# SSD stage: computing the decay matrix and output decay from a padded scratch table of cumulative sums, with some per-task work issued earlier

A Trainium2 kernel in Tile, reviewed for correctness before it was run.

## The reference

~~~python
import math
import jax, jax.numpy as jnp
from jax import lax
import numpy as np
D_MODEL = 1024
BATCH = 1
SEQ = 1024
DEPTH = 2
DEC_BATCH = 1
DEC_SEQ = 64
PAST_LEN = 2048
CHUNK = 64
N_A = DEPTH // 2
N_B = DEPTH - N_A
EPS = 1e-6
D_INNER = 2 * D_MODEL
SSM_HEAD_DIM = 64
SSM_HEADS = D_INNER // SSM_HEAD_DIM
SSM_GROUPS = 4
HEADS_PER_GROUP = SSM_HEADS // SSM_GROUPS
SSM_STATE = 128
CONV_W = 4
CONV_DIM = D_INNER + 2 * SSM_GROUPS * SSM_STATE
IN_PROJ = D_INNER + CONV_DIM + SSM_HEADS
ATT_HEAD_DIM = 64
ATT_HEADS = D_MODEL // ATT_HEAD_DIM
ATT_DIM = ATT_HEADS * ATT_HEAD_DIM
BAND_CHUNKS = 8
BAND_PAST = BAND_CHUNKS * CHUNK
REL_CLIP = 256
FFN_HIDDEN = ((8 * D_MODEL + 3 * 256 - 1) // (3 * 256)) * 256
kernel_name = 'hybrid_ssd_chunkband_stream_step'
def rmsnorm(x, w):
    xf = x.astype(jnp.float32)
    y = xf * lax.rsqrt(jnp.mean(xf * xf, axis=-1, keepdims=True) + EPS)
    return (y * w.astype(jnp.float32)).astype(x.dtype)
def swiglu(u, w_in, w_out):
    g, up = jnp.split(u @ w_in, 2, axis=-1)
    return (jax.nn.silu(g) * up) @ w_out
def ssd_scan(x, dt, A, Bm, Cm, h0):
    b, L = x.shape[:2]
    Q = CHUNK if L % CHUNK == 0 else L
    nc = L // Q
    G, J, P, N = SSM_GROUPS, HEADS_PER_GROUP, SSM_HEAD_DIM, SSM_STATE
    xd = (x * dt[..., None]).reshape(b, nc, Q, G, J, P)
    Bc = Bm.reshape(b, nc, Q, G, N)
    Cc = Cm.reshape(b, nc, Q, G, N)
    dA = jnp.moveaxis((dt * A).reshape(b, nc, Q, G, J), 2, -1)
    Acs = jnp.cumsum(dA, axis=-1)
    causal = jnp.tril(jnp.ones((Q, Q), dtype=bool))
    Lm = jnp.exp(jnp.where(causal, Acs[..., :, None] - Acs[..., None, :], -jnp.inf))
    CB = jnp.einsum('bcqgn,bcsgn->bcgqs', Cc, Bc)
    y_diag = jnp.einsum('bcgjqs,bcsgjp->bcqgjp', CB[:, :, :, None] * Lm, xd)
    decay_to_end = jnp.moveaxis(jnp.exp(Acs[..., -1:] - Acs), -1, 2)
    chunk_states = jnp.einsum('bcsgn,bcsgjp->cbgjpn', Bc, xd * decay_to_end[..., None])
    chunk_decay = jnp.moveaxis(jnp.exp(Acs[..., -1]), 1, 0)
    def step(h, inp):
        s, d = inp
        return h * d[..., None, None] + s, h
    h_final, h_prev = lax.scan(step, h0.reshape(b, G, J, P, N), (chunk_states, chunk_decay))
    y_off = jnp.einsum('bcqgn,cbgjpn->bcqgjp', Cc, h_prev) * jnp.moveaxis(jnp.exp(Acs), -1, 2)[..., None]
    y = (y_diag + y_off).reshape(b, L, SSM_HEADS, P)
    return y, h_final.reshape(b, SSM_HEADS, P, N)
def ssd_mixer(u, h0, conv_prev, w_in, conv_w, conv_b, dt_bias, A_log, D_skip, gnorm_w, w_out):
    b, L, _ = u.shape
    zxbcdt = u @ w_in
    z = zxbcdt[..., :D_INNER]
    xbc = zxbcdt[..., D_INNER:D_INNER + CONV_DIM]
    dt_raw = zxbcdt[..., D_INNER + CONV_DIM:]
    padded = jnp.concatenate([conv_prev.astype(xbc.dtype), xbc], axis=1)
    conv = conv_b
    for k in range(CONV_W):
        conv = conv + padded[:, k:k + L] * conv_w[k]
    new_conv = padded[:, L:]
    xbc = jax.nn.silu(conv).astype(jnp.float32)
    xs = xbc[..., :D_INNER].reshape(b, L, SSM_HEADS, SSM_HEAD_DIM)
    Bm = xbc[..., D_INNER:D_INNER + SSM_GROUPS * SSM_STATE].reshape(b, L, SSM_GROUPS, SSM_STATE)
    Cm = xbc[..., D_INNER + SSM_GROUPS * SSM_STATE:].reshape(b, L, SSM_GROUPS, SSM_STATE)
    dt = jax.nn.softplus(dt_raw.astype(jnp.float32) + dt_bias.astype(jnp.float32))
    A = -jnp.exp(A_log.astype(jnp.float32))
    y, h_final = ssd_scan(xs, dt, A, Bm, Cm, h0.astype(jnp.float32))
    y = y + xs * D_skip.astype(jnp.float32)[:, None]
    y = y.reshape(b, L, D_INNER) * jax.nn.silu(z.astype(jnp.float32))
    yg = y.reshape(b, L, SSM_GROUPS, D_INNER // SSM_GROUPS)
    yg = yg * lax.rsqrt(jnp.mean(yg * yg, axis=-1, keepdims=True) + EPS)
    y = (yg.reshape(b, L, D_INNER) * gnorm_w.astype(jnp.float32)).astype(u.dtype)
    return y @ w_out, h_final.astype(u.dtype), new_conv
def shared_kv(x, kv_norm_w, w_kv):
    b, L, _ = x.shape
    kv = (rmsnorm(x, kv_norm_w) @ w_kv).reshape(b, L, 2, ATT_HEADS, ATT_HEAD_DIM)
    return kv[:, :, 0], kv[:, :, 1]
def band_attend(q, k, v, qpos, kpos, rel_bias):
    dist = jnp.clip(qpos[:, None] - kpos[None, :], -REL_CLIP, REL_CLIP) + REL_CLIP
    bias = rel_bias[:, dist].astype(jnp.float32)
    qc = qpos // CHUNK
    kc = kpos // CHUNK
    valid = (kpos[None, :] >= 0) & (kc[None, :] <= qc[:, None]) & (kc[None, :] >= qc[:, None] - BAND_CHUNKS)
    s = jnp.einsum('bqhd,bkhd->bhqk', q, k).astype(jnp.float32) * (ATT_HEAD_DIM ** -0.5) + bias
    s = jnp.where(valid, s, -jnp.inf)
    p = jax.nn.softmax(s, axis=-1).astype(v.dtype)
    return jnp.einsum('bhqk,bkhd->bqhd', p, v)
def prompt_band_attention(q, k, v, rel_bias):
    b, L = q.shape[:2]
    nc = L // CHUNK
    band = BAND_PAST + CHUNK
    pad = jnp.zeros((b, BAND_PAST, ATT_HEADS, ATT_HEAD_DIM), k.dtype)
    kp = jnp.concatenate([pad, k], axis=1)
    vp = jnp.concatenate([pad, v], axis=1)
    def one_chunk(c):
        start = c * CHUNK
        qc = lax.dynamic_slice_in_dim(q, start, CHUNK, axis=1)
        kc = lax.dynamic_slice_in_dim(kp, start, band, axis=1)
        vc = lax.dynamic_slice_in_dim(vp, start, band, axis=1)
        qpos = start + jnp.arange(CHUNK)
        kpos = start - BAND_PAST + jnp.arange(band)
        return band_attend(qc, kc, vc, qpos, kpos, rel_bias)
    out = lax.map(one_chunk, jnp.arange(nc))
    return jnp.moveaxis(out, 0, 1).reshape(b, L, ATT_DIM)
def sample_band_attention(q, k_new, v_new, k_cache, v_cache, rel_bias):
    b, L = q.shape[:2]
    R = k_cache.shape[1]
    k = jnp.concatenate([k_cache.astype(k_new.dtype), k_new], axis=1)
    v = jnp.concatenate([v_cache.astype(v_new.dtype), v_new], axis=1)
    qpos = PAST_LEN + jnp.arange(L)
    kpos = jnp.concatenate([PAST_LEN - R + jnp.arange(R), PAST_LEN + jnp.arange(L)])
    return band_attend(q, k, v, qpos, kpos, rel_bias).reshape(b, L, ATT_DIM)
def setup_inputs(seed: int = 0) -> dict:
    key = jax.random.key(seed)
    ks = jax.random.split(key, 24)
    f32 = jnp.float32
    def nrm(k, shape, scale):
        return scale * jax.random.normal(k, shape, f32)
    cache_rows = min(BAND_PAST, PAST_LEN)
    dt0 = jnp.exp(jax.random.uniform(ks[10], (N_A, SSM_HEADS), f32, math.log(1e-3), math.log(1e-1)))
    dt_bias = dt0 + jnp.log(-jnp.expm1(-dt0))
    A_log = jnp.log(jax.random.uniform(ks[11], (N_A, SSM_HEADS), f32, 1.0, 16.0))
    return {
        'x_prompt': nrm(ks[0], (BATCH, SEQ, D_MODEL), 1.0),
        'x_sample': nrm(ks[1], (DEC_BATCH, DEC_SEQ, D_MODEL), 1.0),
        'state_ssm': nrm(ks[2], (N_A, DEC_BATCH, SSM_HEADS, SSM_HEAD_DIM, SSM_STATE), 0.5),
        'state_conv': nrm(ks[3], (N_A, DEC_BATCH, CONV_W - 1, CONV_DIM), 1.0),
        'cache_k': nrm(ks[4], (DEC_BATCH, cache_rows, ATT_HEADS, ATT_HEAD_DIM), 1.0),
        'cache_v': nrm(ks[5], (DEC_BATCH, cache_rows, ATT_HEADS, ATT_HEAD_DIM), 1.0),
        'norm_w': 1.0 + nrm(ks[6], (DEPTH, 4, D_MODEL), 0.05),
        'ssm_w_in': nrm(ks[7], (N_A, D_MODEL, IN_PROJ), D_MODEL ** -0.5),
        'ssm_conv_w': nrm(ks[8], (N_A, CONV_W, CONV_DIM), CONV_W ** -0.5),
        'ssm_conv_b': nrm(ks[9], (N_A, CONV_DIM), 0.02),
        'ssm_dt_bias': dt_bias,
        'ssm_A_log': A_log,
        'ssm_D': 1.0 + nrm(ks[12], (N_A, SSM_HEADS), 0.1),
        'ssm_norm_w': 1.0 + nrm(ks[13], (N_A, D_INNER), 0.05),
        'ssm_w_out': nrm(ks[14], (N_A, D_INNER, D_MODEL), D_INNER ** -0.5),
        'kv_norm_w': 1.0 + nrm(ks[15], (D_MODEL,), 0.05),
        'w_kv': nrm(ks[16], (D_MODEL, 2 * ATT_DIM), D_MODEL ** -0.5),
        'attn_w_q': nrm(ks[17], (N_B, D_MODEL, ATT_DIM), D_MODEL ** -0.5),
        'attn_rel_bias': nrm(ks[18], (N_B, ATT_HEADS, 2 * REL_CLIP + 1), 0.3),
        'attn_w_o': nrm(ks[19], (N_B, ATT_DIM, D_MODEL), ATT_DIM ** -0.5),
        'ffn_w_in': nrm(ks[20], (DEPTH, D_MODEL, 2 * FFN_HIDDEN), D_MODEL ** -0.5),
        'ffn_w_out': nrm(ks[21], (DEPTH, FFN_HIDDEN, D_MODEL), FFN_HIDDEN ** -0.5),
    }
def reference(x_prompt, x_sample, state_ssm, state_conv, cache_k, cache_v, norm_w,
              ssm_w_in, ssm_conv_w, ssm_conv_b, ssm_dt_bias, ssm_A_log, ssm_D, ssm_norm_w, ssm_w_out,
              kv_norm_w, w_kv, attn_w_q, attn_rel_bias, attn_w_o, ffn_w_in, ffn_w_out):
    xp, xs = x_prompt, x_sample
    bp, bs = xp.shape[0], xs.shape[0]
    ssm_p, conv_p, ssm_s, conv_s = [], [], [], []
    kp = vp = ks = vs = None
    for layer in range(DEPTH):
        nw = norm_w[layer]
        if layer < N_A:
            a = layer
            params = (ssm_w_in[a], ssm_conv_w[a], ssm_conv_b[a], ssm_dt_bias[a], ssm_A_log[a],
                      ssm_D[a], ssm_norm_w[a], ssm_w_out[a])
            h0 = jnp.zeros((bp, SSM_HEADS, SSM_HEAD_DIM, SSM_STATE), jnp.float32)
            c0 = jnp.zeros((bp, CONV_W - 1, CONV_DIM), xp.dtype)
            mp, hp_new, cp_new = ssd_mixer(rmsnorm(xp, nw[0]), h0, c0, *params)
            ms, hs_new, cs_new = ssd_mixer(rmsnorm(xs, nw[0]), state_ssm[a], state_conv[a], *params)
            ssm_p.append(hp_new)
            conv_p.append(cp_new)
            ssm_s.append(hs_new)
            conv_s.append(cs_new)
        else:
            if layer == N_A:
                kp, vp = shared_kv(xp, kv_norm_w, w_kv)
                ks, vs = shared_kv(xs, kv_norm_w, w_kv)
            i = layer - N_A
            qp = (rmsnorm(xp, nw[0]) @ attn_w_q[i]).reshape(bp, -1, ATT_HEADS, ATT_HEAD_DIM)
            qs = (rmsnorm(xs, nw[0]) @ attn_w_q[i]).reshape(bs, -1, ATT_HEADS, ATT_HEAD_DIM)
            mp = prompt_band_attention(qp, kp, vp, attn_rel_bias[i]) @ attn_w_o[i]
            ms = sample_band_attention(qs, ks, vs, cache_k, cache_v, attn_rel_bias[i]) @ attn_w_o[i]
        xp = xp + rmsnorm(mp, nw[1])
        xs = xs + rmsnorm(ms, nw[1])
        xp = xp + rmsnorm(swiglu(rmsnorm(xp, nw[2]), ffn_w_in[layer], ffn_w_out[layer]), nw[3])
        xs = xs + rmsnorm(swiglu(rmsnorm(xs, nw[2]), ffn_w_in[layer], ffn_w_out[layer]), nw[3])
    rows_p = min(BAND_PAST, xp.shape[1])
    return (xp, xs, jnp.stack(ssm_p), jnp.stack(conv_p), kp[:, -rows_p:], vp[:, -rows_p:],
            jnp.stack(ssm_s), jnp.stack(conv_s), ks, vs)
_drawn_inputs = setup_inputs
def setup_inputs(seed=0):
    import zlib
    import numpy as np
    out = dict(_drawn_inputs(seed))
    spreads = {}
    factors = {}
    for name, (base, spread) in spreads.items():
        noise = np.random.default_rng([zlib.crc32(name.encode()), seed]).standard_normal(out[name].shape)
        drawn = base * np.exp(spread * noise) if base else spread * noise
        out[name] = __import__('jax').numpy.asarray(drawn.astype(out[name].dtype))
    for name, factor in factors.items():
        out[name] = (out[name] * factor).astype(out[name].dtype)
    return out
~~~

## The kernel before

This version produced NaN or inf:

~~~text
NonfiniteError: dt.float32@MT_991_set:[[768, 128], [1, 128]]_acted has 715 nonfinite elements, 4.364013671875%
~~~

Parts that the change does not touch are left out, as marked.

~~~python
from contextlib import ExitStack
import concourse.bass as bass
import concourse.tile as tile
from concourse import mybir
from concourse.masks import make_identity
from concourse._compat import with_exitstack
F32 = mybir.dt.float32
F32R = mybir.dt.float32r
I32 = mybir.dt.int32
AF = mybir.ActivationFunctionType
ALU = mybir.AluOpType
PSUM = bass.MemoryType.PSUM
DRAM = bass.MemoryType.DRAM
P = 128
D = 1024
KD = D // P
TP = 1024
TS = 64
T = TP + TS
SL = [(0, 384), (384, 384), (768, 320)]
NSL = len(SL)
QS = [(0, 256), (256, 256), (512, 288), (800, 288)]
BO, BN = (0, 512), (512, 576)
NCH = 9
CHL = [128] * 8 + [64]
HEADS = 32
XT = 16
NG = 4
FT = 22
AH = 16
WIN = 640
PAST = 512
EPS = 1e-6
GAP_A, GAP_B = 1.8, 1.2
RB_WAIT = 4.8
CHW = ((13.1, 8.8, 18.0), (7.5, 6.0, 20.5)), ((9.0, 5.2, 15.0), (10.5, 8.0, 21.0))
AT_W1, AT_W2 = 6.0, 2.5
SSD_GAP, SSD_D = 4.4, 6.5
ST_W, ST_RB = (6.5, 22.0, 22.0), (6.0, 1.0, 1.0)
TB_W, TB_V = 1.0, 14.0
ES = 0.5, 0.5, 0.0
OS = 1.9, 1.4
EP_W, ER_W, EQ_W = (9.4, 9.4, 2.2), (8.9, 8.9, 3.3), (11.0, 11.0)
HIP = 3000
BYP = 0, 0, 800, 800
CHP, OPP = ((300, 1500), (1500, 1500)), ((0, 1200), (1200, 1200))
LDP, ENP, ATP = 1500, (0, 0, 1500), 1000
RWP = 3000, 0, 0
KBUF = 5
RAWB, HLB, SGB = 2, 3, 5
NR, NRX = 16, 13
PGS = (0,), (1,), (2,), (3,), (4,), (5,)
NB0 = 6
BIG, TOP = 1e30, 3e38
NACC = 3
RL, RP = 0.274060676, (-5.145514965, 10.804858208, -11.997578621, 8.987062454)
LP = (
# ... lines 58 to 60 left out
MMR = 2360.0
C_NW = 0
C_KVW = 64
C_CW = 72
C_CB = 168
C_GN = 192
C_D = 208
NPC = 224
def nwc(layer, i):
    return C_NW + (layer * 4 + i) * 8
class Stream:
    def __init__(self):
        self.t = 0.0
        self.tasks = []
    def spawn(self, gen, delay=0.0):
        self.tasks.append([self.t + delay, None, gen])
    def _step(self, task):
# ... lines 78 to 106 left out
class Ring:
# ... lines 108 to 112 left out
    def get(self):
        assert self.free(), self.tag
        self.live += 1
        return self.pool.tile(self.shape, self.dtype, tag=self.tag, bufs=self.bufs, name=self.tag)
# ... lines 117 to 124 left out
class Cells:
# ... lines 126 to 129 left out
    def room(self, k):
        have = self.left()
        for r, m in self.rings:
            have += min(m, r.bufs - r.live) * (r.shape[1] // self.n)
        return have >= k
    def get(self):
# ... lines 136 to 168 left out
class Weights:
# ... lines 170 to 212 left out
    def pair(self, it):
        r0, r1 = it["raw"]
        b11, b21, b12, b22 = r0[:, :512], r0[:, 512:], r1[:, :512], r1[:, 512:]
        if "T" not in it:
# ... lines 217 to 219 left out
            g = self.nc.gpsimd.tensor_tensor
            g(ta[:, 512:], b22, b12, op=ALU.subtract)
            g(tb[:, :512], b12, b11, op=ALU.subtract)
            return True
        ta, tb = it["T"]
# ... lines 225 to 234 left out
        if "sums" not in it:
            v = self.nc.vector.tensor_tensor
            with self.tc.high_priority(self.pri):
                v(ta[:, :512], ta[:, 512:], b11, op=ALU.add)
                v(tb[:, 512:], b21, ta[:, :512], op=ALU.subtract)
            it["of"][0].put()
            it["sums"] = True
# ... lines 242 to 253 left out
    def part(self, it, key, ring, v, eng=None):
# ... lines 255 to 259 left out
        if it.get("acc"):
            with self.tc.high_priority(self.pri):
                self.nc.scalar.copy(h, v)
                self.nc.scalar.activation(lo, h, AF.Copy, scale=-1.0)
            self.nc.gpsimd.dma_start(lo, it["src"][0], accum_op=ALU.add)
            it[key] = h, lo
            return
        with self.tc.high_priority(self.pri):
            self.nc.scalar.copy(h, v)
            (eng or self.eng or self.nc.vector).tensor_tensor(lo, v, h, op=ALU.subtract)
        it[key] = h, lo
    def scaled(self, it, r):
        self.used.append(self.hl)
        t = self.hl.get()
        for k in range(KD):
            sl, c = slice(k * P, (k + 1) * P), it["kscale"][:, k:k + 1]
            self.nc.scalar.activation(t[:, 0, sl], r[:, sl], AF.Copy, scale=c)
        for k in range(KD):
            sl, c = slice(k * P, (k + 1) * P), it["kscale"][:, k:k + 1]
            self.nc.vector.scalar_tensor_tensor(t[:, 1, sl], r[:, sl], c, t[:, 0, sl], op0=ALU.mult, op1=ALU.subtract)
        it["w"] = t[:, 0, :], t[:, 1, :]
    def get(self):
# ... lines 282 to 288 left out
PRODS = [
# ... lines 290 to 297 left out
):
    nc = tc.nc
    V, A, G, PE = nc.vector, nc.scalar, nc.gpsimd, nc.tensor
    ctx.enter_context(tc.manual_schedule(engines={mybir.EngineType.PE}))
    st = Stream()
    def pool(es, name, bufs=1, **kw):
        return es.enter_context(tc.tile_pool(reuse_waits="tile", name=name, bufs=bufs, **kw))
    cp = pool(ctx, "cp")
    dr = ctx.enter_context(tc.tile_pool(name="dr", bufs=1, space=DRAM))
# ... lines 307 to 311 left out
    ident = cp.tile([P, P], F32, name="ident")
    make_identity(nc, ident)
    ones = cp.tile([P, P], F32, name="ones")
    G.memset(ones, 1.0)
    pcs = cp.tile([P, NPC], F32, name="pcs")
    A.activation(ones[:, 0:1], ones[:, 0:1], AF.Square)
    idle = pax.tile([P, 512], F32, tag="ax", name="idle")
    for _ in range(17):
        PE.matmul(idle[:, :P], ones, ones, start=True, stop=True)
    rst = cp.tile([P, NCH, NG], F32, name="rst")
    x1d = dr.tile([P, KD, T], F32, name="x1d")
    x2d = dr.tile([P, KD, T], F32, name="x2d")
    x3d = dr.tile([P, KD, T], F32, name="x3d")
    yd_ = dr.tile([P, XT, T], F32, name="yscr")
    ac_ = dr.tile([HEADS, T], F32, name="ascr")
    od_ = dr.tile([P, KD, T], F32, name="oscr")
    hd_ = [dr.tile([P, FT, T], F32, name=f"hscr{i}") for i in range(2)]
    xTv = xT.rearrange("(t p) n -> p t n", p=P)
    yTv = yT_o.rearrange("(t p) n -> p t n", p=P)
    R = Ring(rp, "r", NR, [P, 1152])
    RX = Ring(None, "rx", 0, [P, 1024])
    W = Weights(
        nc, Ring(wp, "raw", RAWB, [P, 1024]), Ring(wp, "hl", HLB, [P, 2, 1024], F32R),
        Ring(None, "half", 0, [P, 2, 512], F32R), Ring(None, "tt", 0, [P, 1024]),
# ... lines 336 to 338 left out
    UC = Cells(384, (R, 99))
# ... lines 340 to 345 left out
    def ax(name):
        return pax.tile([P, 512], F32, tag="ax", name=name)
    def mm(name):
        return pmm.tile([P, 512], F32, tag="mm", name=name)
# ... lines 350 to 364 left out
    def unit(w, u, n, evac, parts=2, pl=None):
        ps_ = mm("mm") if pl is None else pl.tile([P, 512], F32, tag="mm", name="mmx")
# ... lines 367 to 369 left out
    def ssum_start(n):
        t = nsb.tile([P, 384], F32, tag="ssum", bufs=3, name="ssum")
# ... lines 372 to 374 left out
    def add_sq(ssum, src, n, first, eng=None):
        if first:
            A.activation(ssum[:, :n], src, AF.Square)
        else:
            q = nsb.tile([P, 384], F32, tag="sq", bufs=2, name="sq")
            A.activation(q[:, :n], src, AF.Square)
            (eng or G).tensor_tensor(ssum[:, :n], ssum[:, :n], q[:, :n], op=ALU.add)
    def rstd(ssum, inv, r, nb, more=None):
        sp = ax("nst")
        if more is None:
            for i in range(nb):
                PE.transpose(sp[:, i * P:(i + 1) * P], ssum[:, i * P:(i + 1) * P], ident)
        else:
            for j, t in enumerate((ssum, more)):
# ... lines 389 to 391 left out
        with tc.high_priority(HIP):
            v = nsb.tile([P, 12], F32, tag="nv", bufs=2, name="nv")
# ... lines 394 to 408 left out
    def bcast(r, a, n, rb=None):
        bp = ax("nbp")
        for i in range((a + n + P - 1) // P):
            PE.transpose(bp[:, i * P:(i + 1) * P], r[:, i:i + 1].to_broadcast([P, P]), ident)
        if rb is None:
            rb = nsb.tile([P, 384], F32, tag="rb", bufs=1, name="rb")
        A.activation(rb[:, :n], bp[:, a:a + n], AF.Copy, scale=RL)
        return rb[:, :n]
    def rb_steps(ssum, n, out, wait=None, rb=None, more=None):
        nb = (n + P - 1) // P
        nr = nsb.tile([P, 4], F32, tag="nr", bufs=2, name="nr")
# ... lines 420 to 424 left out
    def apply_split(src, rb, wcol, n, dh, dl, eng=0):
        f = nsb.tile([P, 384], F32, tag="sq", bufs=2, name="uf")
        if eng:
            G.tensor_tensor(f[:, :n], src, rb, op=ALU.mult)
            A.activation(dh, f[:, :n], AF.Copy, scale=wcol)
            V.scalar_tensor_tensor(dl, f[:, :n], wcol, dh, op0=ALU.mult, op1=ALU.subtract)
        else:
            V.scalar_tensor_tensor(f[:, :n], src, wcol, rb, op0=ALU.mult, op1=ALU.mult)
            A.copy(dh, f[:, :n])
            V.tensor_tensor(dl, f[:, :n], dh, op=ALU.subtract)
    u, ucells = {}, {}
    def u_slice(s):
# ... lines 437 to 456 left out
    MGS = ((0, 1, 2), (3, 4, 5), (6, 7))
# ... lines 458 to 463 left out
    def build_y():
        for q, half in ((0, 0), (1, 0), (0, 1), (1, 1), (2, 0), (3, 0), (2, 1), (3, 1)):
# ... lines 466 to 468 left out
            for kh in range(2):
# ... lines 470 to 474 left out
                with tc.high_priority(BYP[q]):
                    for k in range(4):
                        t_ = stage[0]()[:, :n]
                        nc.sync.dma_start(t_, yd_[:, 4 * g + k, o:o + n])
                        V.scalar_tensor_tensor(t_, t_, col(C_GN + 4 * g + k), rb, op0=ALU.mult, op1=ALU.mult)
                        A.copy(h[:, k, :], t_)
                        V.tensor_tensor(l_[:, k, :], t_, h[:, k, :], op=ALU.subtract)
                        got.append((h[:, k, :], l_[:, k, :]))
                yield 0.5, 0
            uy[half][q] = got
    def project(qs, uq, y, src, after=None, early=None, pl=None):
        ss = {}
        for mg in MGS:
            ws = early if early and mg is MGS[0] else [W.get() for _ in mg]
            for q in qs:
                n = QS[q][1]
                st.wait_for(lambda: q in uq)
                for m, w_ in zip(mg, ws):
                    ym = y[q][m // 4][:, m % 4, :]
                    def ev(ps):
                        with tc.high_priority(HIP):
                            if src is None:
                                A.copy(ym, ps[:, :n])
                            else:
                                V.tensor_tensor(ym, src[q][m // 4][:, m % 4, :], ps[:, :n], op=ALU.add)
# ... lines 500 to 513 left out
    with ExitStack() as es:
        pyy = es.enter_context(tc.tile_pool(reuse_waits="tile", name="pyy", bufs=4, space=PSUM))
        sb1 = es.enter_context(tc.tile_pool(reuse_waits="tile", name="sb1", bufs=1))
        sb2 = es.enter_context(tc.tile_pool(reuse_waits="tile", name="sb2", bufs=2))
        U = sb1.tile([P, P], F32, name="U")
        G.memset(U, 1.0)
        G.affine_select(U, U, pattern=[[1, P]], compare_op=ALU.is_ge, fill=0.0, base=0, channel_multiplier=-1)
        stk = sb1.tile([64, 32], F32, name="stk")
        V.tensor_tensor(stk, ident[0:64, 0:32], ident[0:64, 32:64], op=ALU.add)
        pbs = sb1.tile([P, 64], F32, name="pbs")
        nc.gpsimd.dma_start(pbs, pb)
        scs = sb1.tile([P, 24, 3], F32, name="scs")
        nc.gpsimd.dma_start(scs, sconv)
        cst = sb1.tile([P, 24, 6], F32, name="cst")
        negA = sb1.tile([P, 32], F32, name="negA")
        HW = NCH * HEADS
        def tab(name, pool=sb1):
            return pool.tile([P, NCH, HEADS], F32, name=name, bufs=1)
        def fl(t):
            return t.rearrange("p a b -> p (a b)")
        def hb(ap):
            return ap.unsqueeze(1).to_broadcast([P, NCH, HEADS])
        dt, nac, dec, cd = tab("dt"), tab("nac"), tab("dec"), tab("cd")
        tabs = []
        dtT = [sb2.tile([P, 384], F32, tag="zs", bufs=3, name="dtT") for _ in SL]
        G.memset(dtT[2][:64, 320:], 0.0)
        dtw = [sb2.tile([P, 4, 64], F32R, tag="Bn", bufs=4, name="dtw") for _ in range(2)]
        def table_task():
            ps = ax("dtn")
            for c in range(NCH):
                PE.matmul(ps[:, c * 32:(c + 1) * 32], dtT[c // 3][:64, (c % 3) * P:(c % 3 + 1) * P], stk, start=True, stop=True)
            with tc.high_priority(HIP):
                tt_ = [sb2.tile([P, 3, P], F32, tag=tg, bufs=2, name="tt") for tg in ("xe", "xe")]
                t0, t1 = (fl(t_)[:, :HW].rearrange("p (a b) -> p a b", b=HEADS) for t_ in tt_)
                t3 = dec
                V.tensor_tensor(t0, ps[:, :HW].rearrange("p (a b) -> p a b", b=HEADS), hb(pbs[:, 0:32]), op=ALU.add)
                V.scalar_tensor_tensor(fl(t1), fl(t0), -1.0, fl(t0), op0=ALU.mult, op1=ALU.min)
                A.activation(fl(t1), fl(t1), AF.Exp)
                V.tensor_scalar(fl(t3), fl(t1), LP[-1], None, op0=ALU.mult)
                for c_ in LP[-2::-1]:
# ... lines 554 to 560 left out
            with tc.high_priority(HIP):
                V.tensor_copy(fl(nac), pa[:, :HW])
            yield 0.5, 1.0
            pl_ = ax("lastp")
            PE.matmul(pl_[:, :HW], ones, fl(t0), start=True, stop=True)
            with tc.high_priority(HIP):
                for s, (o, n) in enumerate(SL):
                    ps = pyy.tile([P, 512], F32, tag="yy", name="acT")
                    for i in range(3):
                        c = 3 * s + i
                        L = CHL[c]
                        PE.transpose(ps[:32, i * P:i * P + L], nac[:L, c, :], ident[:L, :L])
                    row = sb2.tile([P, 384], F32, tag="xd", name="row")
                    A.copy(row[:32, :n], ps[:32, :n])
                    nc.sync.dma_start(ac_[:, o:o + n], row[:32, :n])
                V.tensor_tensor(fl(dec), fl(nac), pl_[:, :HW], op=ALU.subtract)
                A.activation(fl(cd), pl_[:, :HW], AF.Exp, scale=-1.0)
                A.activation(fl(dec), fl(dec), AF.Exp)
            yield 1.7, 2.5
            tabs.append(1)
        rbs = [sb1.tile([P, 384], F32, name=f"rb{s}") for s in range(NSL)]
        def scaled(dst, ps, s, a, n):
            V.tensor_tensor(dst, ps[:, a:a + n], rbs[s][:, a:a + n], op=ALU.mult)
        def dt_unit(us, n, pl, tg):
            ps = pl.tile([P, 512], F32, tag=tg, name="dtp")
# ... lines 586 to 590 left out
        class Conv:
            def __init__(self, ct, tag, bufs):
                self.ct, self.tag, self.bufs, self.dst, self.prev = ct, tag, bufs, {}, None
            def __call__(self, s, ps_):
                ct = self.ct
                dst = self.dst[s] = sb2.tile([P, 384], F32, tag=self.tag, bufs=self.bufs, name=self.tag)
                raw = sb2.tile([P, 390], F32, tag="craw", bufs=4, name="craw")
# ... lines 598 to 601 left out
                if s < 2:
                    w_ = 384
                    scaled(raw[:, 3:387], ps_, s, 0, 384)
                    self.prev = sb2.tile([P, 4], F32, tag="halo", bufs=6, name="halo")
# ... lines 606 to 613 left out
                cw = C_CW + ct * 4
                A.activation(dst[:, :w_], raw[:, 0:w_], AF.Identity, bias=col(C_CB + ct), scale=col(cw))
                for k in range(1, 4):
                    V.scalar_tensor_tensor(
# ... lines 618 to 627 left out
        def group_task(g, s):
            g_, s_ = divmod(3 * g + s - 4, 3)
            yield 0, 0, lambda: 3 * g + s < 4 or so["C"] > 3 * (4 * g_ + 3) + s_
            BT, CT = (c_.dst[s] for c_ in grp_t[g])
            n = SL[s][1]
            Bn = sb2.tile([P, 3, P], F32, tag="Bn", bufs=4, name="Bn")
            CB = sb2.tile([P, 384], F32, tag="CB", bufs=4, name="CB")
            bc_t[g, s] = Bn, CB
            ps = ax("bnp")
            for i in range(3):
                PE.transpose(ps[:, i * P:(i + 1) * P], BT[:, i * P:(i + 1) * P], ident)
            V.tensor_copy(Bn, ps[:, :3 * P].rearrange("p (a b) -> p a b", b=P))
            yield 0.33, 1.5
            ps = ax("cbp")
            for i in range(3):
                sl = slice(i * P, (i + 1) * P)
                PE.matmul(ps[:, sl], BT[:, sl], CT[:, sl], start=True, stop=True)
            V.tensor_tensor(
                CB.rearrange("p (a b) -> p a b", b=P), ps[:, :384].rearrange("p (a b) -> p a b", b=P),
                U.unsqueeze(1).to_broadcast([P, 3, P]), op=ALU.mult,
            )
            yield 0.65, 1.0
            cb_done.append((g, s))
        bc_t = {}
        cb_done = []
        hst = {}
        so = dict(A=0, B=0, C=0, D=0, tA=0, tC=0)
        ssgs = {}
        def ssd_task(j, s):
            g, jj = divmod(j, 4)
            xsT = pair_t[j].dst[s]
            CT = grp_t[g][1].dst[s]
            o, n = SL[s]
            q = 3 * j + s
            yield 0, 0, lambda: tabs and so["C"] >= q - 3
            MT = sb2.tile([P, 2, 384], F32, tag="bp", bufs=4, name="MT")
            nc.sync.dma_start(MT[:, :, :n], bass.AP(ac_.tensor, ac_.offset + 2 * j * T + o, [[0, P], [T, 2], [1, n]]))
            yield 0, 0, lambda: (g, s) in cb_done and so["A"] == q and so["C"] >= q - 1 and st.t >= so["tA"]
            Bn, CB = bc_t[g, s]
            if s == 2:
                h0 = sb2.tile([P, P], F32, tag="h0", bufs=1, name="h0")
                nc.sync.dma_start(h0, h0T[:, j * P:(j + 1) * P])
            pt = ax("xtp")
            for i in range(3):
                PE.transpose(pt[:, i * P:(i + 1) * P], xsT[:, i * P:(i + 1) * P], ident)
            xd = sb2.tile([P, 3, P], F32, tag="xd", name="xd")
            xe = sb2.tile([P, 3, P], F32, tag="xe", name="xe")
            def hd(ap):
                return ap.rearrange("p a (h d) -> p a h d", d=64)
            def tb(t_):
                return t_[:, 3 * s:3 * s + 3, 2 * j:2 * j + 2].unsqueeze(3).to_broadcast([P, 3, 2, 64])
            V.tensor_tensor(hd(xd), hd(pt[:, :384].rearrange("p (a b) -> p a b", b=P)), tb(dt), op=ALU.mult)
            G.tensor_tensor(hd(xe), hd(xd), tb(dec), op=ALU.mult)
            ea = sb2.tile([P, 384], F32, tag="ea", name="ea")
            for e in range(2):
                A.activation(ea[64 * e:64 * e + 64, :n], MT[64 * e:64 * e + 64, e, :n], AF.Exp, scale=-1.0)
            for e in range(2):
                for i in range(3):
                    c = 3 * s + i
                    m_ = MT[:, e, i * P:i * P + CHL[c]]
                    A.activation(m_, m_, AF.Exp, bias=nac[:, c, 2 * j + e:2 * j + e + 1], scale=-1.0)
            V.scalar_tensor_tensor(
                MT[:, :, :n], MT[:, :, :n], TOP, CB[:, :n].unsqueeze(1).to_broadcast([P, 2, n]), op0=ALU.min, op1=ALU.mult,
            )
            so["A"] = q + 1
            so["tA"] = st.t + SSD_GAP
            yield 0.35, 4.5, lambda: so["B"] == q
            sp = ax("sp")
            for i in range(3):
                PE.matmul(sp[:, i * P:(i + 1) * P], Bn[:, i, :], xe[:, i, :], start=True, stop=True)
            hs = []
            for i in range(3):
                c = 3 * s + i
# ... lines 701 to 704 left out
                hn = sb2.tile([P, P], F32, tag="h", bufs=6, name="hn")
# ... lines 706 to 717 left out
                if c == 8:
                    nc.sync.dma_start(hs_o[:, j * P:(j + 1) * P], hn)
            so["B"] = q + 1
            yield 0.8, 3.5, lambda: so["C"] == q and so["D"] >= q - 5 and st.t >= so["tC"]
            yp = pyy.tile([P, 512], F32, tag="yy", name="yp")
            for i in range(3):
                L = CHL[3 * s + i]
                for e in range(2):
                    PE.matmul(
                        yp[64 * e:64 * e + 64, i * P:i * P + L], xd[:, i, 64 * e:64 * e + 64],
                        MT[:, e, i * P:i * P + L], start=True, stop=True,
                    )
            yo = pyy.tile([P, 512], F32, tag="yy", name="yo")
            for i in range(3):
                c = 3 * s + i
                L = CHL[c]
                if c > 0:
                    PE.matmul(yo[:, i * P:i * P + L], hs[i], CT[:, i * P:i * P + L], start=True, stop=True)
            y = sb2.tile([P, 384], F32, tag="y", bufs=6, name="y")
            V.scalar_tensor_tensor(y[:, :n], xsT[:, :n], col(C_D + j), yp[:, :n], op0=ALU.mult, op1=ALU.add)
            q0 = P if s == 0 else 0
            V.tensor_tensor(ea[:, q0:n], yo[:, q0:n], ea[:, q0:n], op=ALU.mult)
            G.tensor_tensor(y[:, q0:n], y[:, q0:n], ea[:, q0:n], op=ALU.add)
            so["C"] = q + 1
            so["tC"] = st.t + SSD_GAP
            yield 1.5, 0, lambda: (j, s) in zst and so["D"] == q
            so["D"] = q + 1
            end = V if j == XT - 1 else G
            end.tensor_tensor(y[:, :n], y[:, :n], zst[j, s][:, :n], op=ALU.mult)
            nc.sync.dma_start(yd_[:, j, o:o + n], y[:, :n])
            if jj == 0 and s == 0:
                ssgs[g] = sb2.tile([P, NCH * P], F32, tag="ssg", bufs=1, name="ssg")
# ... lines 750 to 753 left out
            else:
                sq = nsb.tile([P, 384], F32, tag="sq", bufs=2, name="sq")
# ... lines 756 to 763 left out
        def evac_of(kind, i):
            if kind == "z":
                def f(s, p_):
                    n = SL[s][1]
                    zst[i, s] = sb2.tile([P, 384], F32, tag="zs", bufs=3, name="zs")
                    scaled(zst[i, s][:, :n], p_, s, 0, n)
                    A.activation(zst[i, s][:, :n], zst[i, s][:, :n], AF.Silu)
                    if i == 15:
                        drop_u(s)
                        if s == 0:
                            st.spawn(build_y())
                return f
            if kind == "x":
                cvx = pair_t[i] = Conv(i, "xsT", 5)
                def f(s, p_):
                    cvx(s, p_)
                    st.spawn(ssd_task(i, s), SSD_D)
                return f
            if kind == "B":
                grp_t[i] = Conv(16 + i, "BT", 2), Conv(20 + i, "CT", 5)
                return grp_t[i][0]
            cvc = grp_t[i][1]
            def f(s, p_):
                cvc(s, p_)
                st.spawn(group_task(i, s), SSD_D)
            return f
        stage[0] = lambda: sb2.tile([P, 390], F32, tag="craw", bufs=4, name="yt")
        xss, done = [], []
        ssg0 = sb2.tile([P, NCH * P], F32, tag="ssg", bufs=1, name="x0")
        tags = [[], [("bp", 4)] * 4 + [("y", 6)] * 3 + [("ea", 2)], [("ea", 2)] + [("CT", 5)] * 2 + [("xd", 2)] * 2]
        for s, (o, n) in enumerate(SL):
            xs = []
            if s == 0:
                nc.sync.dma_start(pcs, pc)
                for m in range(0, KD, 3):
                    w_ = min(3, KD - m)
                    x0 = R.get()[:, :w_ * n].rearrange("p (k n) -> p k n", k=w_)
                    for a_, b_ in ((0, 1), (1, w_)):
                        nc.sync.dma_start(x0[:, a_:b_, :], xTv[:, m + a_:m + b_, o:o + n])
# ... lines 803 to 808 left out
            for m in range(KD):
                if s == 1 and m < 4:
                    if m % 2 == 0:
                        x2 = sb2.tile([P, 2, 384], F32, tag="bp", bufs=4, name="x0")
                    xt = x2[:, m % 2, :n]
                elif m < len(tags[s]):
                    xt = sb2.tile([P, 384], F32, tag=tags[s][m][0], bufs=tags[s][m][1], name="x0")[:, :n]
# ... lines 816 to 820 left out
            if s == 1:
                dtr = sb2.tile([P, 384], F32, tag="Bn", bufs=4, name="dtr")
                dtr3 = dtr[:, :256].rearrange("p (k m) -> p k m", m=32)
                nc.sync.dma_start(dtr3, w_dt.rearrange("p (k m) -> p k m", m=32))
        def raw_u(s):
            u_slice(s)
            with tc.high_priority(RWP[s]):
                for m, (uh, ul) in enumerate(u[s]):
                    A.activation(uh, xss[s][m], AF.Copy, scale=col(nwc(0, 0) + m))
                    V.scalar_tensor_tensor(ul, xss[s][m], col(nwc(0, 0) + m), uh, op0=ALU.mult, op1=ALU.subtract)
        def start_norm(s, wait):
            n, xs = SL[s][1], xss[s]
# ... lines 833 to 840 left out
        for s in range(NSL):
            raw_u(s)
            st.spawn(start_norm(s, ST_W[s]))
            st.pump()
            if s == 0:
                for i, d_ in enumerate(dtw):
                    A.copy(d_[:, :, 0:32], dtr3[:, 4 * i:4 * i + 4, :])
                    V.tensor_tensor(d_[:, :, 32:64], dtr3[:, 4 * i:4 * i + 4, :], d_[:, :, 0:32], op=ALU.subtract)
                A.activation(negA, pbs[:, 32:64], AF.Exp)
        first = [("B", 0), ("C", 0), ("x", 0)]
        ws = [W.get(), W.get()]
# ... lines 852 to 862 left out
        for s in range(NSL):
            us, n = u[s], SL[s][1]
            pl, tg = pyy, "yy"
            if s:
                dps = dt_unit(us, n, pl, tg)
                st.pump()
                if s == 2:
                    pend[2] = [dps]
                    scale_dt(1)
                    scale_dt(2)
                    st.spawn(table_task(), TB_W)
            box = []
            for i in range(3):
                ps = mm("mm") if i else pl.tile([P, 512], F32, tag=tg, name="mmp")
# ... lines 877 to 889 left out
        for grp in order:
# ... lines 891 to 898 left out
            for i, s in seq:
                kd_, jj_ = grp[i]
                q = 3 * jj_ + s
                if kd_ == "x":
                    st.wait_for(lambda: so["C"] > q - 5)
                elif kd_ == "z":
                    st.wait_for(lambda: so["D"] > q - 3)
                elif kd_ == "C" and q >= 5:
                    g_, s_ = divmod(q - 5, 3)
                    st.wait_for(lambda: so["C"] > 3 * (4 * g_ + 3) + s_)
                unit(ws[i], u[s], SL[s][1], lambda p_: ev[i](s, p_))
                if s == 2:
# ... lines 911 to 916 left out
        project((0, 1), uy[0], ya, None)
        st.wait_for(lambda: so["D"] == 3 * XT and len(rst_done) == NG * NSL)
    class Ops:
        def __init__(self, b, layer):
            self.layer, self.b, self.n, self.hl, self.rings, self.y = layer, b, BN[b] // 2, {}, {}, {}
            self.plain = {}
    OPI = dict(a11=0, s2=1, a12=2, s3=5, s1=3, a22=6, s4=4)
    def op_build(ops, done, when=lambda: True):
# ... lines 925 to 941 left out
        def split(nm_, keep=False):
# ... lines 943 to 949 left out
            with tc.high_priority(OPP[ops.layer][ops.b]):
                A.copy(h, L[nm_])
                V.tensor_tensor(l_, L[nm_], h, op=ALU.subtract)
            if not keep:
                rg[nm_].put()
# ... lines 955 to 960 left out
        sums = (
            ("s3", "a11", "a21", ALU.subtract, V), ("s2", "a22", "s3", ALU.subtract, V),
            ("s1", "a21", "a22", ALU.add, V), ("s4", "a12", "s2", ALU.subtract, V),
        )
        if ops.b:
# ... lines 966 to 1027 left out
    KCH = ((0, 8), (8, 8), (16, 6))
    def plain_pairs(ts, ops, hd, px, tmp):
        n = ops.n
        ws = [(W.get(), W.get()) for t_ in ts]
        for q in range(2):
            st.wait_for(lambda: all(a_ in ops.plain for a_ in (f"a{q + 1}1", f"a{q + 1}2")))
            uq = ops.plain[f"a{q + 1}1"] + ops.plain[f"a{q + 1}2"]
            for t_, w2 in zip(ts, ws):
                x = tmp.tile([P, n], F32, tag=("p1", "u3")[q] + f"{t_ % 2}", name="x")
# ... lines 1037 to 1047 left out
    def run_pair(t_, pr, bs, ends, ops, hd, px, tmp, apart=False):
        tb = {b: {} for b in bs}
        for (p_, key, c0, i), b in [(x, b) for b in bs for x in PRODS] if apart else [(x, b) for x in PRODS for b in bs]:
            h, v = pr[key]
            n, x = ops[b].n, tb[b]
            def t_new(tag):
                return tmp.tile([P, n], F32, tag=f"{tag}{b if len(bs) > 1 else t_ % 2}", name=tag)
            st.wait_for(lambda: i in ops[b].hl)
            ah, al = ops[b].hl[i]
            ps = (px.tile([P, 512], F32, tag="mm", name="px") if p_ != P1 else mm("px"))[:, :n]
# ... lines 1058 to 1068 left out
            with tc.high_priority(HIP):
                if p_ == P1:
                    x["p1"] = t_new("p1")
                    A.copy(x["p1"], ps)
                elif p_ == P6:
                    x["u2"] = t_new("u2")
# ... lines 1075 to 1098 left out
    def back(layer, start, cpost, xsrc, xmid, cpre, cpost2, xout, rb_out, done2):
        hd = hd_[layer]
        dn, ops, phase, hid = [], [Ops(0, layer), Ops(1, layer)], [0], [{}, {}, {}]
        with ExitStack() as es:
# ... lines 1103 to 1105 left out
            stage[0] = lambda: sgp.tile([P, 384], F32, tag="sg", bufs=SGB, name="sg")
            def loader():
                for s, (o, n) in enumerate(SL):
                    yield 0, 0, lambda: phase[0] > (s > 0)
                    cells = Cells(n, *(((RX, 99), (R, 8)), ((R, 9), (RX, 99)), ((RX, 99), (R, 3)))[s])
                    for k in range(FT):
# ... lines 1112 to 1115 left out
                        with tc.high_priority(LDP):
                            nc.sync.dma_start(t_, hd[:, k, o:o + n])
                            A.copy(h_, t_)
                            V.tensor_tensor(l_, t_, h_, op=ALU.subtract)
                        hid[s][k] = h_, l_, c, cells
            def end_load(s):
# ... lines 1122 to 1128 left out
            def end(s, y, ss, more=None):
# ... lines 1130 to 1137 left out
                if more is not None:
                    xps = {}
                    def hold(ms):
                        for m in ms:
                            xps[m] = mm("xp") if m > 3 else px.tile([P, 512], F32, tag="mm", name="xp")
                            PE.matmul(xps[m][:, :n], ident, xs[m][0], start=True, stop=False)
                    got = next(steps)
                    hold(range(4))
# ... lines 1146 to 1148 left out
                    for m in range(KD):
                        ym = y[:, m, :n]
                        V.scalar_tensor_tensor(ym, ym, col(cpost2 + m), out[0], op0=ALU.mult, op1=ALU.mult)
                        if m in xps:
                            PE.matmul(xps[m][:, :n], ident, ym, start=False, stop=True)
                            A.copy(ym, xps[m][:, :n])
                        else:
                            V.tensor_tensor(ym, ym, xs[m][0], op=ALU.add)
# ... lines 1157 to 1178 left out
                for m in range(KD):
                    uh, ul = u[s][m]
                    with tc.high_priority(ENP[s]):
                        A.copy(uh, y[:, m, :n])
                        V.tensor_tensor(ul, y[:, m, :n], uh, op=ALU.subtract)
                        if m % 4 == 3:
                            A.activation(y[:, m - 3:m + 1, :n], y[:, m - 3:m + 1, :n], AF.Square)
# ... lines 1186 to 1195 left out
            with ExitStack() as e2:
# ... lines 1197 to 1200 left out
                ops[0].yring, ops[1].yring = RX, R
                start(ops, px, lambda q, y, ss: st.spawn(chain(layer, q, y, ss, cpost, xsrc, xmid, cpre, dn)), dn)
                for ts in PGS:
                    if ts == PGS[1]:
# ... lines 1205 to 1215 left out
                for t_, bs, ends in [(t_, (0, 1), (0,) if t_ == FT - 1 else ()) for t_ in range(NB0, FT)] + [(t_, (1,), (1,) if t_ == NB0 - 1 else ()) for t_ in range(NB0)]:
                    run_pair(t_, W.get(), bs, ends, ops, hd, px, tmp, t_ == NB0)
                    W.pri = 0
                    if t_ == FT - 1:
                        phase[0] = 1
                        W.lent.cap = 2
                        st.spawn(loader())
                W.tt.bufs = W.half.bufs = 0
            phase[0], W.lent.cap = 2, 1
# ... lines 1225 to 1227 left out
            for s, (o, n) in enumerate(SL):
# ... lines 1229 to 1231 left out
                for m in range(KD):
                    if s == NSL - 1 and m == KD - 1:
                        W.lent.cap = 0
                    ps = px.tile([P, 512], F32, tag="mm", name="po")
# ... lines 1236 to 1255 left out
                    else:
                        with tc.high_priority(HIP):
                            A.copy(y[:, m, :n], ps[:, :n])
                        add_sq(ss, y[:, m, :n], n, m == 0)
                    if m == 3 and s == NSL - 1 and rb_out is None:
                        st.spawn(end_load(s))
                    st.pump()
                st.spawn(end(s, y, ss, more))
            W.pri = 0
            assert RX.live == 0
# ... lines 1266 to 1268 left out
    def start_ssd(ops, px, after, dn):
# ... lines 1270 to 1272 left out
        project((0, 1), uy[1], ops[0].y, ya, lambda q, ss: after(q, ops[0].y[q], ss), pl=px)
        st.spawn(op_build(ops[0], dn, lambda: 3 in uy[1]))
        st.wait_for(lambda: 2 in uy[0] and R.free(4))
        for q in (2, 3):
# ... lines 1277 to 1282 left out
    rba = [rbp.tile([P, 384], F32, tag=f"rbf{s}", name="rbf") for s in range(NSL)]
    done2 = []
    back(0, start_ssd, nwc(0, 1), xTv, x1d, nwc(0, 2), nwc(0, 3), x2d, rba, done2)
    NEG = -BIG
    H2 = slice(0, 64), slice(64, 128)
    W_K, W_Q, W_V = (
# ... lines 1289 to 1298 left out
    with ExitStack() as es:
        psS = es.enter_context(tc.tile_pool(reuse_waits="tile", name="psS", bufs=2, space=PSUM))
        sb2 = es.enter_context(tc.tile_pool(reuse_waits="tile", name="sba2", bufs=2))
# ... lines 1302 to 1306 left out
        def load_side(j):
            d = kqv[j]
            Cv = late["sb1"].tile([P, 4, P], F32, tag="Cv", name="Cv")
            nc.sync.dma_start(Cv, cv.rearrange("(c p) d -> p c d", p=P)[:, :, j * P:(j + 1) * P])
            Ck = []
            for e in range(2):
                cr = late["sb3"].tile([P, WIN], F32, tag="sc", bufs=4, name="cr")[:, :PAST]
                nc.sync.dma_start(cr[H2[e], :], ckT[j * P + 64 * e:j * P + 64 * e + 64, :])
                ch_ = late["sb1"].tile([P, PAST], F32R, tag=f"Ck{e}", name=f"Ck{e}")
# ... lines 1316 to 1322 left out
        def load_bias(j):
            bias = []
            for e in range(2):
                bt = late["sb3"].tile([P, WIN], F32, tag="bias", bufs=3, name="bias")
# ... lines 1327 to 1331 left out
        def k_tiles():
            return [sb2.tile([P, 384], F32R, tag=f"K{e}", bufs=KBUF, name=f"K{e}") for e in range(2)]
        def evk(j):
            d = kqv[j]
            def f(s, p_):
                n = SL[s][1]
                st.wait_for(lambda: ("rb", s) in done)
                kf = sb2.tile([P, 384], F32, tag="kqv", bufs=2, name="kf")
# ... lines 1340 to 1350 left out
        def evq(j):
            def f(s, p_):
                n = SL[s][1]
                Q = [[sb2.tile([P, 384], F32R, tag=f"Q{x}{e}", bufs=2, name=f"Q{x}{e}") for x in "hl"] for e in range(2)]
                kqv[j]["Q"][s] = Q
                qf = sb2.tile([P, 384], F32, tag="kqv", bufs=2, name="qf")
# ... lines 1357 to 1368 left out
        def v_task(j, s, vt):
            Vn = kqv[j]["V"][s] = sb2.tile([P, 3, P], F32, tag="Vn", bufs=KBUF, name="Vn")
            pt = ax("vtp")
            for i in range(3):
                L = CHL[3 * s + i]
# ... lines 1374 to 1380 left out
        def evv(j):
            def f(s, p_):
                o, n = SL[s]
                vt = sb2.tile([P, 384], F32, tag="kqv", bufs=2, name="vt")
# ... lines 1385 to 1393 left out
        def att_task(j, b):
# ... lines 1395 to 1400 left out
            L = CHL[b]
# ... lines 1402 to 1422 left out
            for e in range(2):
                sp = psS.tile([P, 2, 512], F32, tag="S", name="S")
# ... lines 1425 to 1430 left out
                sc = late["sb3"].tile([P, WIN], F32, tag="sc", bufs=4, name="sc")
                mx = late["sb3"].tile([P, 4], F32, tag="mx", bufs=4, name="mx")
# ... lines 1433 to 1453 left out
            for e in range(2):
                pT = late["sb3"].tile([P, 5, P], F32, tag="pT", bufs=6, name="pT")
                pt = psS.tile([P, 2, 512], F32, tag="S", name="ptp").rearrange("p a b -> p (a b)")
# ... lines 1457 to 1476 left out
        def values(blocks):
            cost = 0
            while blocks:
# ... lines 1480 to 1497 left out
                if i == 2:
                    o, n = SL[s]
                    ot = late["sb1"].tile([P, 384], F32, tag=f"o7{s}" if j == 7 and s < 2 else "ot", name="ot")
# ... lines 1501 to 1553 left out
        for nm_, bf in (("sb1", 1), ("sb3", 3)):
            late[nm_] = es.enter_context(tc.tile_pool(reuse_waits="tile", name="sba" + nm_, bufs=bf))
# ... lines 1556 to 1596 left out
        for m, w in enumerate(wo):
            unit(w, uo[0], QS[0][1], lambda p_: A.copy(y0[:, m, :], p_[:, :QS[0][1]]), parts=4)
        st.wait_for(lambda: cur["C"] == 8 * NCH and 1 in uo)
    yY = ExitStack()
    def start_att(ops, px, after, dn):
# ... lines 1602 to 1655 left out
_INS = ["xT", "pc", "pb", "sconv", "h0T", "ckT", "cv", "rbrow",
        "w_in", "w_dt", "w_so", "w_kv", "w_q", "w_o", "w_f1", "w_f2"]
_OUTS = [("yT", (D, T)), ("hp", (P, HEADS * 64)), ("hs", (P, HEADS * 64)), ("cst", (P, 24, 6)),
# ... lines 1659 to 1673 left out
def kernel(**inputs):
# ... lines 1675 to 1680 left out
    for name in _INS:
        a = lay[name]
        arrays[f"in_{name}_dram"] = a
        args.append(nc.dram_tensor(f"in_{name}_dram", a.shape, mybir.dt.from_np(a.dtype), kind="ExternalInput").ap())
    for name, shape in _OUTS:
        args.append(nc.dram_tensor(f"out_{name}_dram", shape, F32, kind="ExternalOutput").ap())
# ... lines 1687 to 1691 left out
~~~

## The change

The intra-chunk decay matrix is now formed as exp(-relu(nac_q - nac_s)), so no exponent is positive and the clamp against overflow is no longer needed. The cumulative sums go to a DRAM scratch padded to nine full chunks of 128. One broadcast DMA, one subtract, one Relu and one Exp then cover both heads and all three chunks of a slice. The output decay `ea` gets its own broadcast loads and a third buffer, and this preparation moves to the first step of `ssd_task`, ahead of the pipeline delay.

~~~diff
--- before.py
+++ after.py
@@ -322,9 +322,9 @@
     x1d = dr.tile([P, KD, T], F32, name="x1d")
     x2d = dr.tile([P, KD, T], F32, name="x2d")
     x3d = dr.tile([P, KD, T], F32, name="x3d")
     yd_ = dr.tile([P, XT, T], F32, name="yscr")
-    ac_ = dr.tile([HEADS, T], F32, name="ascr")
+    ac_ = dr.tile([HEADS, NCH * P], F32, name="ascr")
     od_ = dr.tile([P, KD, T], F32, name="oscr")
     hd_ = [dr.tile([P, FT, T], F32, name=f"hscr{i}") for i in range(2)]
     xTv = xT.rearrange("(t p) n -> p t n", p=P)
     yTv = yT_o.rearrange("(t p) n -> p t n", p=P)
@@ -568,12 +568,12 @@
                     ps = pyy.tile([P, 512], F32, tag="yy", name="acT")
                     for i in range(3):
                         c = 3 * s + i
                         L = CHL[c]
-                        PE.transpose(ps[:32, i * P:i * P + L], nac[:L, c, :], ident[:L, :L])
+                        PE.transpose(ps[:32, i * P:(i + 1) * P], nac[:, c, :], ident)
                     row = sb2.tile([P, 384], F32, tag="xd", name="row")
-                    A.copy(row[:32, :n], ps[:32, :n])
-                    nc.sync.dma_start(ac_[:, o:o + n], row[:32, :n])
+                    A.copy(row[:32, :], ps[:32, :384])
+                    nc.sync.dma_start(ac_[:, o:o + 384], row[:32, :])
                 V.tensor_tensor(fl(dec), fl(nac), pl_[:, :HW], op=ALU.subtract)
                 A.activation(fl(cd), pl_[:, :HW], AF.Exp, scale=-1.0)
                 A.activation(fl(dec), fl(dec), AF.Exp)
             yield 1.7, 2.5
@@ -660,10 +660,20 @@
             o, n = SL[s]
             q = 3 * j + s
             yield 0, 0, lambda: tabs and so["C"] >= q - 3
             MT = sb2.tile([P, 2, 384], F32, tag="bp", bufs=4, name="MT")
-            nc.sync.dma_start(MT[:, :, :n], bass.AP(ac_.tensor, ac_.offset + 2 * j * T + o, [[0, P], [T, 2], [1, n]]))
-            yield 0, 0, lambda: (g, s) in cb_done and so["A"] == q and so["C"] >= q - 1 and st.t >= so["tA"]
+            row = ac_.offset + 2 * j * NCH * P + o
+            nc.sync.dma_start(MT, bass.AP(ac_.tensor, row, [[0, P], [NCH * P, 2], [1, 384]]))
+            ea = sb2.tile([P, 384], F32, tag="ea", bufs=3, name="ea")
+            for e in range(2):
+                nc.sync.dma_start(ea[64 * e:64 * e + 64, :n], bass.AP(ac_.tensor, row + e * NCH * P, [[0, 64], [1, n]]))
+            A.activation(ea[:, :n], ea[:, :n], AF.Exp, scale=-1.0)
+            m4, m3 = MT.rearrange("p e (c q) -> p e c q", q=P), MT[:, :, :n]
+            sh = nac[:, 3 * s:3 * s + 3, 2 * j:2 * j + 2].rearrange("p c e -> p e c").unsqueeze(3).to_broadcast([P, 2, 3, P])
+            V.tensor_tensor(m4, m4, sh, op=ALU.subtract)
+            A.activation(m3, m3, AF.Relu)
+            A.activation(m3, m3, AF.Exp, scale=-1.0)
+            yield 0, SSD_D, lambda: (g, s) in cb_done and so["A"] == q and so["C"] >= q - 1 and st.t >= so["tA"]
             Bn, CB = bc_t[g, s]
             if s == 2:
                 h0 = sb2.tile([P, P], F32, tag="h0", bufs=1, name="h0")
                 nc.sync.dma_start(h0, h0T[:, j * P:(j + 1) * P])
@@ -677,19 +687,9 @@
             def tb(t_):
                 return t_[:, 3 * s:3 * s + 3, 2 * j:2 * j + 2].unsqueeze(3).to_broadcast([P, 3, 2, 64])
             V.tensor_tensor(hd(xd), hd(pt[:, :384].rearrange("p (a b) -> p a b", b=P)), tb(dt), op=ALU.mult)
             G.tensor_tensor(hd(xe), hd(xd), tb(dec), op=ALU.mult)
-            ea = sb2.tile([P, 384], F32, tag="ea", name="ea")
-            for e in range(2):
-                A.activation(ea[64 * e:64 * e + 64, :n], MT[64 * e:64 * e + 64, e, :n], AF.Exp, scale=-1.0)
-            for e in range(2):
-                for i in range(3):
-                    c = 3 * s + i
-                    m_ = MT[:, e, i * P:i * P + CHL[c]]
-                    A.activation(m_, m_, AF.Exp, bias=nac[:, c, 2 * j + e:2 * j + e + 1], scale=-1.0)
-            V.scalar_tensor_tensor(
-                MT[:, :, :n], MT[:, :, :n], TOP, CB[:, :n].unsqueeze(1).to_broadcast([P, 2, n]), op0=ALU.min, op1=ALU.mult,
-            )
+            V.tensor_tensor(m3, m3, CB[:, :n].unsqueeze(1).to_broadcast([P, 2, n]), op=ALU.mult)
             so["A"] = q + 1
             so["tA"] = st.t + SSD_GAP
             yield 0.35, 4.5, lambda: so["B"] == q
             sp = ax("sp")
@@ -776,9 +776,9 @@
             if kind == "x":
                 cvx = pair_t[i] = Conv(i, "xsT", 5)
                 def f(s, p_):
                     cvx(s, p_)
-                    st.spawn(ssd_task(i, s), SSD_D)
+                    st.spawn(ssd_task(i, s))
                 return f
             if kind == "B":
                 grp_t[i] = Conv(16 + i, "BT", 2), Conv(20 + i, "CT", 5)
                 return grp_t[i][0]
@@ -789,9 +789,9 @@
             return f
         stage[0] = lambda: sb2.tile([P, 390], F32, tag="craw", bufs=4, name="yt")
         xss, done = [], []
         ssg0 = sb2.tile([P, NCH * P], F32, tag="ssg", bufs=1, name="x0")
-        tags = [[], [("bp", 4)] * 4 + [("y", 6)] * 3 + [("ea", 2)], [("ea", 2)] + [("CT", 5)] * 2 + [("xd", 2)] * 2]
+        tags = [[], [("bp", 4)] * 4 + [("y", 6)] * 3 + [("ea", 3)], [("ea", 3)] + [("CT", 5)] * 2 + [("xd", 2)] * 2]
         for s, (o, n) in enumerate(SL):
             xs = []
             if s == 0:
                 nc.sync.dma_start(pcs, pc)
~~~

## The check

The check is the build for the chip, then a run in the instruction-level simulator with its race detector on. The run must end, and the outputs must be finite and agree with the reference within bounds. The ways it can end:

A. it passes
B. a data race: two accesses to the same memory (SBUF, PSUM or DRAM) that nothing orders, a PSUM bank conflict among them
C. a semaphore race: a wait that different increments can meet, or an increment or clear that is not ordered with a wait and can change what the wait sees
D. deadlock or hang: instructions wait on each other for ever, whether the build finds the cycle, the simulator stops, or the run times out
E. NaN or inf turns up in an output or on the way
F. wrong values: finite, but they differ from the reference by more than the check allows
G. a read of memory that was never written or still holds another tile's data, or an access out of bounds
H. the build refuses the kernel: no space, an operand or instruction that the hardware rules do not allow, or a check of the builder such as low-precision accumulation
I. the chip stops the program with an error

## The review, before the run

**Nonfinite values.** The old code took exp(nac_s - nac_q) for q < s as well, which overflows. The new order is subtract, `AF.Relu`, then `AF.Exp` with `scale=-1.0`, so every result lies in [0, 1]. Entries with q < s become 1. `CB` then zeroes them, because it was already multiplied by `U` (q >= p). On the diagonal both terms are the same fp32 number, so the result is exp(0). `ea` is exp(-nac) with nac >= 0. Safe.

**Scratch layout.** `ac_` is [32, 1152]. The writes cover `o:o + 384` for o = 0, 384 and 768, which ends exactly at 1152. The read starts at `ac_.offset + 2 * j * NCH * P + o`, steps `NCH * P` between the two heads and runs 384. Its largest end is the end of row 31. No byte is read unwritten.

**Padding of chunk 8.** The full transpose now reads `nac[64:, 8, :]`. `V.tensor_copy(fl(nac), pa[:, :HW])` writes all partitions, and the dt source columns are zeroed by `G.memset(dtT[2][:64, 320:], 0.0)`. All 384 columns of `ps[:32]` are written before `A.copy(row[:32, :], ps[:32, :384])`. Columns 320 to 383 of `MT` are subtracted but never used afterwards, since `m3` stops at n.

**Access patterns.** `sh` has steps 1, 32 and 0 over [2, 3, 128], which is three free dimensions. `tb(dt)` already has that form in a `tensor_tensor`. `m4` is a plain split of a contiguous tile. Partition starts match. `ea[64e:64e+64]` takes head 2j+e, which matches the halves of `yp` and `yo`.

**MT slots.** There are four buffers. The gate `so["C"] >= q - 3` means tasks q-3 to q hold one each, so the count is exact.

**ea slots, least trusted.** There are three buffers, yet the same gate lets task q write `ea` while q-3, q-2 and q-1 have not all reached their last read. That makes four tiles on three slots. The load for q must therefore wait for the C step of q-3, which the code emits later.

A cycle would need that C step to depend on `ea` of q. PE order is fixed, so the PE work emitted in between matters:
- It consists of projection units, the transposes of A(q-2) and the state products of B(q-2). A(q-1) requires `so["C"] >= q - 1 - 1` and comes later.
- None of it reads `ea` or `MT` of q.
- Slots for `xsT` (5), `xd` (2), `y` (6) and `yy` do not lead back to `ea` of q either.

The DMA and ACT queues are not under manual order, so the load is simply placed later. This costs time but forms no cycle.

**Task start.** `st.spawn(ssd_task(i, s))` has no delay now, so `grp_t[g][1].dst[s]` is looked up at once. The C unit of the same slice must already be evacuated. `first` lists B, C, x in that order. The order of later groups is not shown, which leaves a small build risk.

**Ordering.** The DRAM reads come after `tabs`, and the hand-built AP on `ac_.tensor` was used before the change. The loads into `ea`, the ACT pass, the DVE product and the GpSimd add are all tile accesses, so Tile orders them. The two `x0` tiles that share tag `ea` were changed to `bufs=3` consistently.

**SBUF.** `ea` grows by 1,536 bytes per partition. Summing the visible tiles of this stage gives R 73,728, weights 32,768, `nsb` about 9,300, `cp` 2,064, `sb1` 11,104 and `sb2` about 82,100. The total is about 211,100 of the roughly 208 KiB (212,992 bytes) that the Trainium skill's SBUF page gives as usable. It fits by under 2 KB, if no large tile is hidden. PSUM use is unchanged.

**Remaining doubt.** The earlier run stopped at `MT`, so it gives no evidence about the steps after it.

Chances: A 68%, B 4%, C 2%, D 8%, E 4%, F 4%, G 3%, H 6%, I 1%.

Forecast: A.

## The result

The version passed the check.

## Why

**The nonfinite values.** The earlier run decides this place. Its message names `MT` with the view `[[768, 128], [1, 128]]`. 768 is MT's row of 2 × 384 elements, so the view is one chunk of 128 columns on 128 partitions. 715 of 16,384 elements is the printed 4.364 %. That fits the old in-place `A.activation(m_, m_, AF.Exp, bias=nac[:, c, 2 * j + e:2 * j + e + 1], scale=-1.0)`. For q < s its exponent nac_s − nac_q is positive and can overflow. The old `TOP` clamp came in a later instruction, after the infinity had been written.

Now `A.activation(m3, m3, AF.Relu)` stands before `A.activation(m3, m3, AF.Exp, scale=-1.0)`, so no exponent is positive. Entries with q < s become 1, and the `CB` product removes them, since `CB` already carries the factor `U`. Dropping the Relu would bring the same overflow back.

**The scratch rows.** The three writes end at 768 + 384 = 1152 = `NCH * P`, the new row length. The MT read uses `[NCH * P, 2]` as its head step, and the `ea` read uses `row + e * NCH * P`. A `T` left in either of these would have read the second head 64 columns too early. A table left at `[HEADS, T]` would have been 64 columns short for the last slice.

**The padded chunk.** `PE.transpose(ps[:32, i * P:(i + 1) * P], nac[:, c, :], ident)` fills all 384 columns before `A.copy(row[:32, :], ps[:32, :384])` reads them. With the old `L`-wide transpose, columns 320 to 383 of the last slice would have been unwritten in that PSUM tile when the wider copy read them.

**`ea` split from MT.** The old code took `ea` from MT before the in-place Exp. MT is now overwritten in the first step, so `ea` gets its own loads from `ac_`. Reading MT for it in the second step would have given the decay matrix instead of the row.

**Slots.** `so["C"] >= q - 3` allows four live tasks, q−3 to q, and MT has four slots. `ea` has three, so the load for q needs the last `ea` read of q−3. In code order, q's first step may stand before the C step of q−3. Only PE is under manual order. The printed PE work that can come in between, such as projections, `group_task` and steps A and B of q−3 and q−2, does not read `ea` or `MT` of q. A(q−1) requires `so["C"] >= q - 2`, so it follows C(q−3). No path leading back is visible, and the build found no cycle, so the load can be placed later. A PE use of q's `ea` emitted before C(q−3) would have closed a cycle; `MT` of q has its own fourth slot and does not wait for C(q−3).

**Task start.** The delay was moved, not removed: `yield 0, SSD_D, lambda: (g, s) in cb_done and so["A"] == q` now holds it. The earlier lookup of `grp_t[g][1].dst[s]` needs the C unit's evacuation first. The run ended, so the lookup never failed.

**Not settled.** No run isolates any single part of the change. The SBUF margin, how often the `ea` load really waits, and the effect on time are all not run.

## On a chip

The Trainium skill's page "ScalarE: Activation LUTs" reports 165 ULP of error measured for Exp on [1, 2) and 187 ULP computed from the tables over [-10, 10], and Exp makes every entry of the decay matrix and of `ea`. Nothing shown is a run on a chip.

## The review in hindsight

The forecast was right. The deciding step was to follow the order subtract, Relu, Exp and note that q < s then yields 1, which `CB` zeroes. Together with the row arithmetic ending at 1152, that closed the known failure and the new padding.

The count of four live tasks against three `ea` slots was also right, and it was carried through to what PE does in between instead of stopping at the mismatch. Its list of that PE work left out `group_task` and steps A and B of q−3, which do not read `ea` of q either.

One part is weaker than it reads. The SBUF sum of about 211,100 bytes leaves out the three `rba` tiles from `rbp`, 4,608 bytes, which are visible further down. If that pool is live during this stage, the sum goes past 212,992. The line that opens the pool is not printed, so "It fits by under 2 KB" was not established. The build's acceptance shows that the kernel fits, not by how much. The review did say that its sum held only if no large tile is hidden.

## What to carry to other kernels

When a masked exponential can overflow, bound its argument before the Exp: a clamp or mask after it comes too late for a check that looks at every intermediate result. When a tail is padded so that one wide instruction can replace several short ones, follow the new width through the producer, the scratch row length, every hand-written stride and the last offset. When loads move earlier, count live tasks against the slots of each tag, and where slots are fewer, check that no engine in fixed order needs the late tile before the holder's last read.
